# A change to a kernel

A Trainium2 kernel in raw Bass. Each change is traced through the code before it is run; then its result is given, and at the end why.

## The inputs

From the reference program:

~~~python
D_MODEL = 1024
BATCH = 1
SEQ = 512
DEPTH = 1
CTX_LEN = 256
GRID_W = 64
GLA_HEADS = 4
GLA_DK = 128
GLA_DV = 256
GLA_RANK = 16
GLA_TAU = 16.0
GLA_CHUNK = 64
GLA_QK = GLA_HEADS * GLA_DK
GLA_V = GLA_HEADS * GLA_DV
RET_HEADS = 4
RET_DK = 128
RET_DV = 256
RET_CHUNK = 128
RET_QK = RET_HEADS * RET_DK
RET_V = RET_HEADS * RET_DV
ROPE_BASE = 10000.0
N_GROUPS = 4
EXPERTS_PER_GROUP = 8
N_EXPERTS = N_GROUPS * EXPERTS_PER_GROUP
TOP_K = 2
EXPERT_FF = 256
MOE_BLOCK = 128
NORM_EPS = 1e-6
IN_SPLITS = (GLA_QK, GLA_QK, GLA_V, GLA_V, GLA_RANK, GLA_RANK,
             RET_QK, RET_QK, RET_V, RET_V, D_MODEL, D_MODEL)
IN_WIDTH = sum(IN_SPLITS)
PLE_DIM = 256
ROPE_THETA = 500000.0
EPS = 1e-6
NEG_INF = -1e30
MIX_WIDTH = D_MODEL
MLA_V_DIM = 64
MLA_NOPE_DIM = 64
MLA_ROPE_DIM = 32
MLA_QK_DIM = MLA_NOPE_DIM + MLA_ROPE_DIM
MLA_WIDTH = MIX_WIDTH // 2
MLA_HEADS = MLA_WIDTH // MLA_V_DIM
MLA_Q_RANK = 3 * D_MODEL // 8
MLA_KV_RANK = 4 * MLA_V_DIM
Q_BLOCK = 128
def setup_inputs(seed=0):
    out = dict(first_inputs(seed))
    for name, value in second_inputs(seed + 1).items():
        if name != "x":
            out[name + "_2"] = value
    return out
def setup_inputs(seed=0):
    import zlib
    import numpy as np
    out = dict(_drawn_inputs(seed))
    spreads = {}
    factors = {}
    for name, (base, spread) in spreads.items():
        noise = np.random.default_rng([zlib.crc32(name.encode()), seed]).standard_normal(out[name].shape)
        drawn = base * np.exp(spread * noise) if base else spread * noise
        out[name] = __import__('jax').numpy.asarray(drawn.astype(out[name].dtype))
    for name, factor in factors.items():
        out[name] = (out[name] * factor).astype(out[name].dtype)
    return out
~~~

## The kernel

This version passes the check below. Parts that the changes do not touch are left out, as marked.

~~~python
# ... lines 1 to 4 stand in the diff
F32 = mybir.dt.float32
U32 = mybir.dt.uint32
I32 = mybir.dt.int32
ALU = mybir.AluOpType
ACT = mybir.ActivationFunctionType
AX = mybir.AxisListType
P = 128
D = 1024
KD = D // P
S = 512
NT = S // P
CT = 256
NCT = CT // P
TOK = S + CT
NCH = TOK // P
WBLK = 512
# ... lines 21 to 33 left out
class Env:
    def __init__(self, nc, ctx, dram):
        self.nc, self.ctx, self.dram = nc, ctx, dram
        self.turns = [0] * 8
        self.tile_no = 0
        self.blocks = []
        self.block_tile = {}
        self.issued = 0
        self.used = 0
        self.shared = {}
        self.chained = 0
    def sb(self, name, shape, dt=F32):
        return self.ctx.enter_context(self.nc.sbuf_tensor(name, shape, dt))
    def sem(self, name):
        return self.ctx.enter_context(self.nc.semaphore(name))
    def again(self, name, n):
        if name not in self.shared:
            self.shared[name] = [self.sem(name), 0]
        sem, base = self.shared[name]
        self.shared[name][1] += n
        return sem, base
# ... lines 55 to 60 left out
    def tiles(self, n):
        return [self.tile() for _ in range(n)]
# ... lines 63 to 74 left out
def load_blocks(env, sp, ahead=2):
# ... lines 76 to 80 left out
        env.issued = b + 1
# ... lines 82 to 84 left out
class Chain:
    def __init__(self, env):
        self.env, self.sem = env, env.again("dve_chain", 0)[0]
    def __call__(self, eng, ins):
        ins.then_inc(self.sem, 1)
        self.env.chained += 1
        eng.wait_ge(self.sem, self.env.chained)
# ... lines 92 to 101 stand in the diff
def stage_modulation(env, rows):
    nc, dram = env.nc, env.dram
    tiles = env.tiles(12)
# ... lines 105 to 107 left out
    with ExitStack() as st:
        row = st.enter_context(nc.sbuf_tensor("ada_row", [2, 6 * D], F32))
# ... lines 110 to 113 left out
        with nc.Block() as block:
# ... lines 115 to 156 left out
            def _(pe):
# ... lines 158 to 174 left out
                for i, t in enumerate(t_bc):
                    bank_ready(env, pe, t)
                    at = (2 if i < 2 else 5) * D + (i % 2) * WBLK
# ... lines 178 to 183 left out
        self.env, self.src, self.nt, self.xn = env, src, nt, xn
# ... lines 185 to 188 left out
        self.inv_done, _ = env.again("norm_inv", 1)
# ... lines 190 to 208 left out
def stage_norm(env, name, src, parts, dst, store=None, made=None):
# ... lines 210 to 213 left out
        rows = made or NormRows(env, st, name, src, nt, st.enter_context(nc.sbuf_tensor(name + "_xn", [P, nt, D], F32)))
# ... lines 215 to 267 left out
    nc, dram = env.nc, env.dram
    hT = env.hT
# ... lines 270 to 276 left out
    for half in range(2):
        v_t.append([(t, env.tile()) for t in range(NCH)])
        b_v.append(env.take_block(v_t[half][-1][1]))
    lr_in, keep_set, e_done, ln_done, g_done, c_done = (
        env.sem(n) for n in ("lr_in", "keep_set", "gate_exp", "gate_ln", "gate_log", "gate_sum"))
# ... lines 282 to 285 left out
        gate = st.enter_context(nc.sbuf_tensor("gate_log", [P, 2 * H1, TOK], F32))
        ea = B.sum
        keep = st.enter_context(nc.sbuf_tensor("keep", [P, TOK], F32))
# ... lines 289 to 376 left out
    G = 1.0 / 16.0
# ... lines 378 to 390 left out
    arg_s, exp_s, mul_s, dec_s, zero_s, sq_s, rms_s, inv_s, nrm_s = (env.sem(n) for n in names)
    with ExitStack() as stk:
        T = lambda n, s: stk.enter_context(nc.sbuf_tensor("g_" + n, s, F32))
# ... lines 394 to 579 left out
    nc, hT = env.nc, env.hT
# ... lines 581 to 586 left out
    (mul_s, mul0), (y_s, _) = env.again("br_gated", KD), env.again("br_merged", 0 if first else KD)
    with ExitStack() as st:
        gate = st.enter_context(nc.sbuf_tensor(name + "_gate", [P, KD, S], F32))
# ... lines 590 to 640 left out
        rows = a.shape[0]
# ... lines 642 to 651 left out
    nc, hT, dram = env.nc, env.hT, env.dram
# ... lines 653 to 659 left out
    for half in range(2):
# ... lines 661 to 706 left out
def by_token(env, pe, t, n, w, i, lo=0):
# ... lines 708 to 713 left out
    nc, dram = env.nc, env.dram
# ... lines 715 to 717 left out
    in_s, kd_s, qd_s, bn_s, mv_s, rms_s, inv_s, nrm_s, o_s = (env.sem("rc_" + n) for n in (
        "in", "kd", "qd", "bn", "mv", "rms", "inv", "nrm", "o"))
    qdec_in = [env.sem(f"rc_qdec_in{i}") for i in range(2)]
    with ExitStack() as stk:
        T = lambda n, s: stk.enter_context(nc.sbuf_tensor("rc_" + n, s, F32))
# ... lines 723 to 869 left out
def stage_rownorm(env, name, dst, row_name, store=None, stored=None):
    nc = env.nc
    row_in, run16 = env.again("row_in", 16)
    sq_s, sq0 = env.again("row_sq", NT)
    rms_s, run = env.again("row_rms", 1)
    inv_s, _ = env.again("row_inv", 1)
# ... lines 876 to 878 left out
        row = st.enter_context(nc.sbuf_tensor(name + "_row", [P, D], F32))
# ... lines 880 to 914 left out
NE = NG * EPG
# ... lines 916 to 920 left out
PICKS = 2
EB = P // 2
LATER = (PICKS * S - PICKS) // EB + 1
NEB = NE + LATER
NB = NEB // 2
SLOT = 2
# ... lines 927 to 931 left out
    nc, dram = env.nc, env.dram
    t_lg, t_rank, t_rows = env.tile(), env.tile(), env.tile()
    in_s, exp_s, pair_s = (env.sem("rt_" + n) for n in ("in", "exp", "pair"))
    with ExitStack() as st:
        T = lambda n, s, d=F32: st.enter_context(nc.sbuf_tensor("rt_" + n, s, d))
        wr, br = T("w", [P, KD, NR]), T("b", [1, NR])
        idx = T("idx", [P, 2, NE])
        before, row_no, block_no = T("before", [P, P]), T("row_no", [P, ROWB]), T("block_no", [P, NB])
# ... lines 940 to 946 left out
        count, count_u, blocks, ends = T("count", [P, NE]), T("count_u", [P, NE], U32), T("blocks", [P, NE]), T("ends", [P, NE])
        starts, at = T("starts", [P, NE]), T("at", [P, NT, NE])
# ... lines 949 to 951 left out
        in_pair, place, unused = T("in_pair", [P, NB]), T("place", [P, NB]), T("unused", [P, NB])
        used, order_e = T("used", [P, LATER]), T("order_e", [P, NEB])
# ... lines 954 to 1089 left out
    nc, dram = env.nc, env.dram
    names = ("idx", "to", "rows_full", "xT_done", "gu_full", "silu_done", "hid_done", "hidT_full", "hidT_done", "dn_full", "y_done")
    idx_s, to_s, rows_full, xT_done, gu_full, silu_done, hid_done, hidT_full, hidT_done, dn_full, y_done = (
        env.sem("ex_" + n) for n in names)
# ... lines 1094 to 1098 left out
        T = lambda n, s, d=F32: st.enter_context(nc.sbuf_tensor("ex_" + n, s, d))
        idx, to = T("idx", [P, SLOT], U32), T("to", [P, SLOT], U32)
# ... lines 1101 to 1108 left out
        def after(i, s):
            return (i, s + 1) if s + 1 < SLOT else (i + 1, 0)
# ... lines 1111 to 1285 left out
    nc, dram = env.nc, env.dram
    got = [env.again(f"gathered{t}", 16 * PICKS)[0] for t in range(NT)]
# ... lines 1288 to 1292 left out
        T = lambda n, s: st.enter_context(nc.sbuf_tensor("es_" + n, s, F32))
# ... lines 1294 to 1345 left out
    nc, dram = env.nc, env.dram
# ... lines 1347 to 1397 left out
    nc, dram = env.nc, env.dram
# ... lines 1399 to 1407 left out
        T = lambda n, s: st.enter_context(nc.sbuf_tensor("le_" + n, s, F32))
# ... lines 1409 to 1487 left out
def stage_attention(env, M, o):
# ... lines 1489 to 1508 left out
    with ExitStack() as st:
        T = lambda n, s: st.enter_context(nc.sbuf_tensor("at_" + n, s, F32))
# ... lines 1511 to 1513 left out
        mx, nm, sums, inv = T("mx", [P, nu]), T("nm", [P, nu]), T("sums", [P, nu]), T("invs", [P, nu])
        with nc.Block() as block:
# ... lines 1516 to 1520 left out
            def _(v):
                v.wait_ge(mask_in, 16)
                for s in range(nu + 2):
                    if s < nu:
                        kind, hd, qt = units[s]
# ... lines 1526 to 1537 left out
                    if s >= 2:
                        u = s - 2
                        kind, hd, qt = units[u]
# ... lines 1541 to 1547 left out
            def _(act):
                for s in range(nu + 1):
                    if s < nu:
                        kind, hd, qt = units[s]
# ... lines 1552 to 1568 left out
            def _(pe):
                for s in range(nu + 2):
                    if s < nu:
                        kind, hd, qt = units[s]
# ... lines 1573 to 1588 left out
                    if s >= 2:
                        u = s - 2
                        kind, hd, qt = units[u]
# ... lines 1592 to 1604 left out
        T = lambda n, s: st.enter_context(nc.sbuf_tensor("mx_" + n, s, F32))
# ... lines 1606 to 1635 left out
PH = 8
PK = 128
HALF = 64
TK = 16
SLOTS = PH * TK
STAIRS = ((0, 1, 16, 0), (1, 3, 8, 16), (4, 4, 4, 40), (8, 8, 1, 56))
NCAND = 64
RING = 8
GT = 2
DT = NT - GT
DS = DT * P
PER = 2 * RING
TURNS = SLOTS // PER
STEP = 4
# ... lines 1650 to 1674 stand in the diff
        keys = T("keys", [P, PK])
        iota = T("iota", [P, TK])
        sc = T("sc", [P, 2, 2, PH, PK])
        rest = T("rest", [P, 2, PH, PK])
        v, ix, ixf = T("v", [P, 2, PH, TK]), T("ix", [P, 2, PH, TK], U32), T("ixf", [P, 2, PH, TK])
        cand, cand2 = T("cand", [P, PH, NCAND]), T("cand2", [P, PH, NCAND])
# ... lines 1681 to 1723 stand in the diff
            @block.tensor
            def _(pe):
                w = [block_view(env, pe, b) for b in blks]
                pe.wait_ge(in_s, 32)
# ... lines 1728 to 1743 left out
                def table(first, last):
                    for m in range(first, last):
                        tl = u_t[m]
                        pe.wait_ge(u_in[m % STEP], 16 * (m // STEP + 1))
                        project(env, pe, tl, env.ps[:, tl[0], 0:DS], u[:, m % STEP, :].rearrange("p (k i) -> p k i", k=KD), 0, P,
                                lambda k: env.hT[:, k, GT * P:S])
                queries(0)
# ... lines 1751 to 1760 stand in the diff
                    for hd, tl in enumerate(q_t[pair]):
                        product_done(env, act, tl)
                        nc.scalar.activation(qp[:, hd, 2 * pair * P:2 * (pair + 1) * P], env.ps[:, tl[0], 0:2 * P],
                                             ACT.Copy).then_inc(env.bank_free[tl[0]], 1)
                def key_scores(t):
                    if t >= 2:
                        act.wait_ge(top_s, t - 1)
# ... lines 1768 to 1774 left out
                def exponentials(t):
                    act.wait_ge(top_s, t + 1)
                    nc.scalar.activation(ex[:, t % 2], ex[:, t % 2], ACT.Exp).then_inc(exp_s, 1)
                def table(first, last):
                    for m in range(first, last):
                        if m >= STEP:
                            act.wait_ge(g_out[m % STEP], 16 * (m // STEP))
                        product_done(env, act, u_t[m])
                        nc.scalar.activation(g[:, m % STEP, :], env.ps[:, u_t[m][0], 0:DS], ACT.Gelu).then_inc(
                            env.bank_free[u_t[m][0]], 1)
                token_rows.on_scalar(act)
                queries(0)
# ... lines 1787 to 1810 stand in the diff
                    ve.wait_ge(exp_s, t + 1)
                    group(ve, [V.reduce_sum(sm[:, 0, :], ex[:, t % 2], axis=AX.X)])
                    group(ve, [V.reciprocal(sm[:, 1, :], sm[:, 0, :])])
                    group(ve, [V.tensor_tensor(gate[:, t, :].rearrange("p (h k) -> p h k", k=TK), ex[:, t % 2],
                                               sm[:, 1, :].unsqueeze(2).broadcast_to([P, PH, TK]), ALU.mult)])
                for t in range(NT):
# ... lines 1817 to 1846 left out
                    group(ve, [stt(place[:, 0], by4, -6.0, place[:, 0], ALU.add, ALU.max),
                               stt(runs[:, 1], runs[:, 0], 2.0, runs[:, 1], ALU.mult, ALU.max)])
# ... lines 1849 to 1878 stand in the diff
        env.sem("pd_" + n) for n in names)
    SCORE, OUT, CB, KT = [4, 5], [0, 1, 2, 3], [6, 7], [6, 7]
    u_blocks, v_blocks = dram["peer_uT"], dram["peer_v"].rearrange("(a b) d -> b a d", b=PK)
    uT = [env.wring[:, 0, s * D:(s + 1) * D] for s in range(STEP)]
    vr = [env.wring[:, 1, s * D:(s + 1) * D] for s in range(STEP)]
    def A(n):
        return env.hT[:, :, S + n * P:S + (n + 1) * P]
    def after(turn, s):
# ... lines 1887 to 1896 stand in the diff
        B = T("onehot", [P, 2, GRP, PB])
        C = T("coef_part", [P, 2, DS, PB])
        W = T("weighted", [P, 2, DS])
        with nc.Block() as block:
# ... lines 1901 to 1907 stand in the diff
                        sp.nop(nofuse=True)
# ... lines 1909 to 1915 stand in the diff
                        sp.nop(nofuse=True)
                        nc.sync.dma_start(uT[s], u_blocks[bass.ds(m, 1)].rearrange("o p n -> p (o n)")).then_inc(table_got[s], 16)
# ... lines 1918 to 1929 stand in the diff
                                                      ).then_inc(idx_s, 1)
                                pool.wait_ge(idx_s, 2 * (turn0 + i) + half + 1)
                                for r in range(RING):
                                    pool.wait_ge(used, n0 + r + 1)
                                    pool.nop(nofuse=True)
                                    nc.gpsimd.indirect_dma_start(
                                        ring[:, r, :], None, dram[table],
                                        bass.IndirectOffsetOnAxis(ap=idx[:, half, r:r + 1], axis=0)).then_inc(got[r], 16)
            @block.tensor
            def _(pe):
                def scores(turn, s):
                    pe.wait_ge(table_got[s], table0 + 32 * turn + 32)
                    for k in range(KD):
                        mm = nc.tensor.matmul(env.ps[:, SCORE[s % 2], 0:DS], uT[s][:, k * P:(k + 1) * P],
                                              env.hT[:, k, GT * P:S], start=(k == 0), stop=(k == KD - 1))
                    mm.then_inc(score_full, 1)
                def coefficients(part, i, s):
                    g = PB * part + STEP * i + s
                    pe.wait_ge(ab_done, 3 * g + 3)
                    pe.wait_ge(c_done, g + 1)
                    for j in range(GRP):
                        mm = nc.tensor.matmul(env.ps[:, CB[s % 2], j * PB:(j + 1) * PB], A(s % 2)[:, j, :], B[:, s % 2, j, :],
                                              start=True, stop=True)
                    mm.then_inc(c_full, 1)
                def outputs(turn, s, stop=False):
                    pe.wait_ge(w_done, STEP * turn + s + 1)
                    for n in range(2 * DT):
                        t, half = n // 2, n % 2
                        mm = nc.tensor.matmul(env.ps[:, OUT[n], :], W[:, s % 2, t * P:(t + 1) * P],
                                              vr[s][:, half * WBLK:(half + 1) * WBLK], start=False, stop=stop)
                    mm.then_inc(out_done, 1)
# ... lines 1961 to 1969 left out
                for b in OUT:
                    nc.tensor.matmul(env.ps[:, b, :], zeros[:], env.hT[:, 0, 0:S], start=True, stop=False)
                pe.wait_ge(keyT_done, 2)
# ... lines 1973 to 1989 stand in the diff
                        outputs(turn, s)
                for s in range(STEP):
                    if s + 1 < STEP:
                        scores(PARTS * TURNS - 1, s + 1)
                    outputs(PARTS * TURNS - 1, s, stop=(s + 1 == STEP))
            @block.scalar
            def _(act):
# ... lines 1997 to 2003 stand in the diff
                    act.wait_ge(c_full, 2 + PB * part + n + 1)
                    act.nop(nofuse=True)
                    nc.scalar.activation(C[:, part % 2, bass.ds(n * GRP, GRP), :],
                                         env.ps[:, CB[s % 2], 0:GRP * PB].rearrange("p (t m) -> p t m", t=GRP),
                                         ACT.Copy).then_inc(c_done, 1)
                act.sem_inc(c_done, 2)
                act.wait_ge(keyT_full, 2)
                nc.scalar.activation(keyT[:, 0:2, :], env.ps[:, KT[0], :].rearrange("p (k t) -> p k t", k=2),
                                     ACT.Copy).then_inc(keyT_done, 1)
                nc.scalar.activation(keyT[:, 2, :], env.ps[:, KT[1], 0:DS], ACT.Copy).then_inc(keyT_done, 1)
# ... lines 2014 to 2037 stand in the diff
                    n = STEP * i + s
                    v.wait_ge(c_full, PB * part + n + 1)
                    g, ts = PB * part + n, bass.ds(n * GRP, GRP)
                    nc.vector.tensor_tensor(B[:, s % 2], iota[:, part * PB:(part + 1) * PB].unsqueeze(1).broadcast_to([P, GRP, PB]),
                                            keyT[:, 1, ts].unsqueeze(2).broadcast_to([P, GRP, PB]), ALU.is_equal).then_inc(ab_done, 1)
                    nc.vector.tensor_tensor(A(s % 2), iota[:].unsqueeze(1).broadcast_to([P, GRP, PK]),
                                            keyT[:, 0, ts].unsqueeze(2).broadcast_to([P, GRP, PK]), ALU.is_equal).then_inc(ab_done, 1)
                    v.wait_ge(ab_done, 3 * g + 1)
                    nc.vector.tensor_tensor(B[:, s % 2], B[:, s % 2], keyT[:, 2, ts].unsqueeze(2).broadcast_to([P, GRP, PB]),
# ... lines 2047 to 2124 stand in the diff
                    nc.vector.tensor_tensor(env.h[:, t, cs], env.h[:, t, cs], env.ps[:, OUT[n], :], ALU.add).then_inc(sum_s, 1)
def stage_embedding(env):
    nc, dram = env.nc, env.dram
    g_t = [env.tiles(NT) for _ in range(2)]
    blks = [env.take_block(t[-1]) for t in g_t]
    in_s, in0 = env.again("proj_in", 16)
    with ExitStack() as st:
        T = lambda n, s: st.enter_context(nc.sbuf_tensor("pl_" + n, s, F32))
        gate = T("gate", [P, NT, D])
# ... lines 2134 to 2162 left out
class Bufs:
    pass
# ... lines 2165 to 2182 left out
        env.hctx = tok.enter_context(nc.sbuf_tensor("ctx_tok", [P, NCT, D], F32))
        xn = tok.enter_context(nc.sbuf_tensor("mix_xn", [P, NT + NCT, D], F32))
        src = lambda t: env.h[:, t, :] if t < NT else env.hctx[:, t - NT, :]
        rows = NormRows(env, tok, "mix", src, NT + NCT, xn)
# ... lines 2187 to 2194 left out
        B.sum, B.tot = A("gla_sum", [P, 2 * H1, TOK]), A("gla_tot", [P, 2 * H1, NCH])
# ... lines 2196 to 2209 left out
def first_experts(env):
# ... lines 2211 to 2214 left out
    with ExitStack() as own:
        E = Bufs()
        E.weight = own.enter_context(nc.sbuf_tensor("pick_weight", [P, PICKS, NT], F32))
        E.pos = own.enter_context(nc.sbuf_tensor("pick_row", [P, PICKS, NT], U32))
        E.row_token = own.enter_context(nc.sbuf_tensor("row_token", [P, NB], U32))
        E.row_place = own.enter_context(nc.sbuf_tensor("row_place", [P, NB], U32))
        E.later_used = own.enter_context(nc.sbuf_tensor("later_used", [P, LATER], I32))
        E.block_expert = own.enter_context(nc.sbuf_tensor("block_expert", [P, NEB], I32))
        E.y_set = env.sem("y_set")
        stage_router(env, E)
        stage_experts(env, E)
        E.proj = own.enter_context(nc.sbuf_tensor("ple_proj", [P, NT, D], F32))
        proj_stored = stage_expert_sum(env, E)
        stage_rownorm(env, "fin1", env.h, "norm_final", stored=proj_stored)
def second_block(env):
# ... lines 2230 to 2233 left out
    with ExitStack() as own:
# ... lines 2235 to 2238 left out
        with nc.sbuf_tensor("mla_c", [P, NT, QR + KVR], F32) as c:
# ... lines 2240 to 2248 left out
    with ExitStack() as own:
        rows = own.enter_context(nc.sbuf_tensor("mem_rows", [P, GT, SLOTS], U32))
# ... lines 2251 to 2258 stand in the diff
def program(nc, dram):
    with ExitStack() as ctx:
        env = Env(nc, ctx, dram)
        env.ps = ctx.enter_context(nc.psum_tensor("ps", [P, 8, WBLK], F32))
        env.bank_full = [env.sem(f"bank_full{b}") for b in range(8)]
        env.bank_free = [env.sem(f"bank_free{b}") for b in range(8)]
        env.w_loaded = [env.sem(f"w_loaded{b}") for b in range(2)]
        env.const_in, env.const_set, env.x_in = env.sem("const_in"), env.sem("const_set"), env.sem("x_in")
        env.ident = env.sb("ident", [P, P])
        env.cols = env.sb("cols", [P, NCOL])
        env.ones = env.sb("ones", [P, P])
        env.eps = env.sb("eps", [P, 1])
        env.ada = env.sb("ada", [P, 48, 2])
        env.gain = env.sb("gain", [P, 3, 8])
        env.gates = env.sb("gates", [P, 2, D])
        env.hT = env.sb("hT", [P, KD, TOK])
        env.h = env.sb("h_tok", [P, NT, D])
        env.wring = env.sb("wring", [P, 2, KD * WBLK])
# ... lines 2277 to 2295 left out
def constants():
# ... lines 2297 to 2302 left out
    for half, pos in enumerate((np.repeat(np.arange(S // 64), 64), np.tile(np.arange(64), S // 64))):
        cs, sn = rope_table(pos, inv, 1)
        for part in range(2):
# ... lines 2306 to 2327 left out
    for name, rows, width, first, rot in (("mla", QH, QH, NOPE, ROT), ("dil", P, DH, 0, DH // 4)):
        half = rot // 2
# ... lines 2330 to 2342 left out
    count = sum(((q - k) % dil == 0) & (abs(q - k) <= win // 2) for win, dil in ((128, 1), (512, 4), (2048, 16)))
# ... lines 2344 to 2349 left out
    place = np.zeros((P, NB), f)
# ... lines 2351 to 2397 left out
def kernel(**inputs):
# ... lines 2399 to 2401 left out
    arrays, dram = {}, {}
    for n, v in layout(inputs).items():
        arrays["in_" + n] = np.ascontiguousarray(v)
        dram[n] = nc.dram_tensor("in_" + n, v.shape, mybir.dt.from_np(v.dtype), kind="ExternalInput").ap()
# ... lines 2406 to 2412 stand in the diff
    return r.results[0]["out"].reshape(1, S, D)
~~~

## The check

Each version is built for the chip and then run in the instruction-level simulator with its race detector on. The run must end, and the outputs must be finite and agree with the reference within bounds. A version can fail by a data race, a semaphore race, a deadlock, NaN or inf, wrong values, a read of memory that it has not written, or a refusal by the build. The simulator fills memory that was never written with NaN and refuses most reads of bytes that still belong to an earlier tile.

## Change 1, to the kernel above

~~~diff
--- before.py
+++ after.py
@@ -1,4 +1,5 @@
 from contextlib import ExitStack
+import itertools
 import numpy as np
 import concourse.bass as bass
 from concourse import mybir
@@ -92,10 +93,13 @@
 class Group:
     def __init__(self, env):
         self.env, self.sem = env, env.again("dve_chain", 0)[0]
-    def __call__(self, eng, steps):
+    def __call__(self, eng, steps, then=None):
         for ins in steps:
             ins.then_inc(self.sem, 1)
             self.env.chained += 1
+        if then is not None:
+            for _ in range(FILL):
+                then()
         eng.wait_ge(self.sem, self.env.chained)
 def col(env, name, j=0, n=1):
     return env.cols[:, COL0[name] + j:COL0[name] + j + n]
@@ -1650,25 +1654,26 @@
 PARTS = 2 * GT
 PB = PK // PARTS
 GRP = KD
-MIDDLE = PB * 5 // 8
-EARLY = PB
-LATE = (SLOTS - EARLY) * RING // PB
-def stage_memory_route(env, rows, pairs, gate, xg):
+AHEAD = PARTS - 1
+FIRST = AHEAD * PB
+TABLE = (8, 36, 66)
+FILL = 2
+def stage_memory_route(env, rows, pairs, gate, xg, G):
     nc, dram = env.nc, env.dram
     pair_tiles = lambda: env.tiles(PH)
     score_tiles = lambda: [[env.tile() for half in range(2)] for hg in range(2)]
     q_t, s_t = [pair_tiles()], [score_tiles(), score_tiles()]
     q_t.append(pair_tiles())
+    u_t = env.tiles(TABLE[0])
     s_t.append(score_tiles())
-    u_t = env.tiles(MIDDLE)
+    u_t += env.tiles(TABLE[1] - TABLE[0])
     s_t.append(score_tiles())
-    u_t += env.tiles(PB - MIDDLE)
+    u_t += env.tiles(FIRST - TABLE[1])
     blks = [env.take_block(q_t[1][3]), env.take_block(q_t[1][7])]
-    rounds = PB // STEP
+    rounds = FIRST // STEP
     u_in = [env.again(f"table_in{n}", 16 * rounds)[0] for n in range(STEP)]
     g_out = [env.sem(f"pk_g_out{n}") for n in range(STEP)]
-    in_s, top_s, exp_s, place_s, match_s = (env.sem("pk_" + n) for n in (
-        "in", "top", "exp", "place", "match"))
+    in_s, top_s, exp_s, rows_s = (env.sem("pk_" + n) for n in ("in", "top", "exp", "rows"))
     with ExitStack() as st:
         T = lambda n, s, d=F32: st.enter_context(nc.sbuf_tensor("pk_" + n, s, d))
         qp = T("qp", [P, PH, S])
@@ -1681,43 +1686,45 @@
         top, pos = T("top", [P, PH, TK]), T("pos", [P, PH, TK], U32)
         ab, abf = T("ab", [P, 2, PH, TK], U32), T("abf", [P, 2, PH, TK])
         posf, runs, place = T("posf", [P, PH, TK]), T("runs", [P, 3, PH, TK]), T("place", [P, 2, PH, TK])
-        eq = T("eq", [P, 2, PH * TK, TK])
+        eq = (env.hT[:, :, S:].rearrange("p h (k j) -> p h k j", j=TK), T("eq", [P, PH, TK, TK])[:])
         pick = T("pick", [P, 2, PH * TK])
         ex, sm = T("ex", [P, 2, PH, TK]), T("sm", [P, 2, PH])
-        u, g = T("u", [P, STEP, D]), T("g", [P, STEP, DS])
-        row = T("row", [P, D])
+        u, g = T("u", [P, STEP, D]), env.gates[:, 0, :].rearrange("p (n i) -> p n i", n=STEP)
+        row = env.gates[:, 1, :]
         token_rows = NormRows(env, st, "ffn2_rows", lambda t: env.h[:, t, :], GT, xg)
         row_in, row0 = env.again("row_in", 16)
         row_done, done0 = env.again("row_done", GT)
-        flat = [P, PH * TK, TK]
+        grid = [P, PH, TK, TK]
         def match(a):
-            return nc.vector.tensor_tensor(eq[:, a], iota[:].unsqueeze(1).broadcast_to(flat),
-                                           place[:, a].rearrange("p h k -> p (h k)").unsqueeze(2).broadcast_to(flat), ALU.is_equal)
-        def number(E, a):
-            by_head = eq[:, a].rearrange("p (h k) j -> p h k j", k=TK)
-            return E.tensor_tensor(by_head, by_head, ixf[:, a].unsqueeze(2).broadcast_to([P, PH, TK, TK]), ALU.mult)
+            return nc.vector.tensor_tensor(eq[a], iota[:].unsqueeze(1).unsqueeze(1).broadcast_to(grid),
+                                           place[:, a].unsqueeze(3).broadcast_to(grid), ALU.is_equal)
+        def number(a):
+            return nc.vector.tensor_tensor(eq[a], eq[a], ixf[:, a].unsqueeze(2).broadcast_to(grid), ALU.mult)
         with nc.Block() as block:
             @block.gpsimd
             def _(pool):
-                for t in range(NT):
-                    pool.wait_ge(place_s, t + 1)
-                    number(nc.gpsimd, 1).then_inc(match_s, 1)
+                pool.wait_ge(rows_s, 1)
+                for n in range(SLOTS):
+                    if n >= RING:
+                        pool.wait_ge(G.used, n - RING + 1)
+                    nc.gpsimd.indirect_dma_start(G.ring[:, n % RING, :], None, dram["peer_u"], bass.IndirectOffsetOnAxis(
+                        ap=rows[:, 0, n:n + 1], axis=0)).then_inc(G.got[n % RING], 16)
             @block.sync
             def _(sp):
                 nc.sync.dma_start(keys[:], dram["peer_keys"]).then_inc(in_s, 16)
                 nc.sync.dma_start(iota[:], dram["iota16"]).then_inc(in_s, 16)
-                nc.sync.dma_start(row[:], dram["g_ffn_row"].broadcast_to([P, D])).then_inc(row_in, 16)
+                nc.sync.dma_start(row, dram["g_ffn_row"].broadcast_to([P, D])).then_inc(row_in, 16)
                 load_blocks(env, sp, 0)
                 def store(m):
                     evacuated(env, sp, u_t[m])
                     nc.sync.dma_start(dram["g_dram"][m], g[:, m % STEP, :]).then_inc(g_out[m % STEP], 16)
-                for m in range(PB):
+                for m in range(FIRST):
                     if m >= STEP:
                         product_done(env, sp, u_t[m - STEP])
                     nc.sync.dma_start(u[:, m % STEP, :], dram["peer_uT"][m]).then_inc(u_in[m % STEP], 16)
                     if m >= STEP:
                         store(m - STEP)
-                for m in range(PB - STEP, PB):
+                for m in range(FIRST - STEP, FIRST):
                     store(m)
                 for n in range(STEP):
                     sp.wait_ge(g_out[n], 16 * rounds)
@@ -1751,10 +1758,11 @@
                 key_scores(0)
                 key_scores(1)
                 queries(1)
+                table(0, TABLE[0])
                 key_scores(2)
-                table(0, MIDDLE)
+                table(TABLE[0], TABLE[1])
                 key_scores(3)
-                table(MIDDLE, PB)
+                table(TABLE[1], FIRST)
             @block.scalar
             def _(act):
                 def queries(pair):
@@ -1787,24 +1795,35 @@
                 key_scores(0)
                 key_scores(1)
                 queries(1)
+                table(0, TABLE[0])
                 exponentials(0)
                 key_scores(2)
-                table(0, MIDDLE // 2)
+                table(TABLE[0], TABLE[1])
                 exponentials(1)
-                table(MIDDLE // 2, MIDDLE)
                 key_scores(3)
+                table(TABLE[1], TABLE[2])
                 exponentials(2)
-                table(MIDDLE, PB)
+                table(TABLE[2], FIRST)
                 exponentials(3)
             @block.vector
             def _(ve):
                 V = nc.vector
-                group = Group(env)
+                chain = Group(env)
+                dots = itertools.count()
+                def dot():
+                    n = next(dots)
+                    if n < SLOTS:
+                        ve.wait_ge(G.got[n % RING], G.got0[n % RING] + 16 * (n // RING) + 16)
+                        V.tensor_tensor_reduce(G.ring[:, n % RING, :], G.ring[:, n % RING, :], xg[:, 0, :], 1.0, 0.0,
+                                               ALU.mult, ALU.add, G.coef[:, n:n + 1]).then_inc(G.used, 1)
+                def group(eng, steps):
+                    chain(eng, steps, dot if gathering else None)
+                gathering = False
                 token_rows.on_vector(ve)
                 ve.wait_ge(token_rows.done, token_rows.done0 + GT)
                 ve.wait_ge(row_in, row0 + 16)
                 for t in range(GT):
-                    V.tensor_tensor(xg[:, t, :], xg[:, t, :], row[:], ALU.mult).then_inc(row_done, 1)
+                    V.tensor_tensor(xg[:, t, :], xg[:, t, :], row, ALU.mult).then_inc(row_done, 1)
                 ve.wait_ge(in_s, 32)
                 halves = [(half, hd) for half in range(2) for hd in range(PH)]
                 def finish(t):
@@ -1849,30 +1868,32 @@
                     group(ve, [stt(place[:, 0], posf[:], -48.0, place[:, 0], ALU.add, ALU.max),
                                stt(runs[:, 2], runs[:, 1], 4.0, runs[:, 2], ALU.mult, ALU.max)])
                     group(ve, [V.tensor_tensor(place[:, 1], posf[:], runs[:, 2], ALU.subtract)])
-                    match(1).then_inc(place_s, 1)
-                    group(ve, [match(0)])
-                    group(ve, [number(V, 0)])
-                    ve.wait_ge(match_s, t + 1)
-                    group(ve, [V.reduce_sum(pick[:, a, :], eq[:, a], axis=AX.X) for a in range(2)])
+                    group(ve, [match(a) for a in range(2)])
+                    group(ve, [number(a) for a in range(2)])
+                    group(ve, [V.reduce_sum(pick[:, a, :].rearrange('p (h k) -> p h k', k=TK), eq[a], axis=AX.X) for a in range(2)])
                     if t < GT:
                         group(ve, [V.scalar_tensor_tensor(pick[:, 0, :], pick[:, 0, :], float(PK), pick[:, 1, :],
                                                           ALU.mult, ALU.add)])
                         group(ve, [V.tensor_copy(rows[:, t, :], pick[:, 0, :])])
+                        if t == 0:
+                            ve.sem_inc(rows_s, 1)
+                            gathering = True
                     else:
                         group(ve, [V.tensor_copy(pairs[:, t - GT], pick[:])])
                     if t >= 1:
                         finish(t - 1)
                 finish(NT - 1)
-def stage_memory(env, rows, pairs, gate, xg):
+                for _ in range(SLOTS):
+                    dot()
+def stage_memory(env, rows, pairs, gate, xg, G):
     nc, dram = env.nc, env.dram
-    assert PB == TURNS * STEP == DS // GRP and PER % STEP == 0 and EARLY // RING + PB // RING == TURNS
-    got, got0 = zip(*(env.again(f"gathered{r}", 16 * 2 * GT * SLOTS // RING) for r in range(RING)))
+    assert PB == TURNS * STEP == DS // GRP
+    got, got0, used, ring, coef = G.got, G.got0, G.used, G.ring, G.coef
     table_got, table0 = [], 0
     for n in range(STEP):
         sem, table0 = env.again(f"table_in{n}", 32 * PK // STEP)
         table_got.append(sem)
-    used, idx_s, dot_s, act_s, coef_s, sum_s = (env.sem("pm_" + n) for n in (
-        "used", "idx", "dot", "gelu", "coef", "sum"))
+    idx_s, dot_s, act_s, coef_s, sum_s = (env.sem("pm_" + n) for n in ("idx", "dot", "gelu", "coef", "sum"))
     names = ("const", "zero", "keyT_full", "keyT_done", "score_full", "gelu_done", "w_done", "out_done", "ab_done",
              "c_full", "c_done")
     const_in, zero_s, keyT_full, keyT_done, score_full, gelu_done, w_done, out_done, ab_done, c_full, c_done = (
@@ -1887,10 +1908,8 @@
         return (turn, s + 1) if s + 1 < STEP else (turn + 1, 0)
     with ExitStack() as st:
         T = lambda n, s, d=F32: st.enter_context(nc.sbuf_tensor("pm_" + n, s, d))
-        ring = T("ring", [P, RING, D])
         idx = T("idxs", [P, 2, RING], U32)
-        dots = T("dots", [P, LATE])
-        coef = T("coefs", [P, SLOTS])
+        dots = T("dots", [P, 5 * RING])
         acc = T("acc", [P, 2, D])
         iota, zeros = T("iota", [P, PK]), T("zeros", [P, P])
         keyT = T("keyT", [P, 3, DS])
@@ -1901,7 +1920,7 @@
             @block.sync
             def _(sp):
                 nc.sync.dma_start(iota[:], dram["row_numbers"]).then_inc(const_in, 16)
-                with sp.Fori(0, TURNS) as i:
+                with sp.Fori(0, AHEAD * TURNS) as i:
                     for s in range(STEP):
                         m = STEP * i + s
                         sp.wait_ge(out_done, STEP - 1 + m)
@@ -1909,7 +1928,7 @@
                         nc.sync.dma_start(W[:, s % 2, :], dram["g_dram"][bass.ds(m, 1)].rearrange("o p n -> p (o n)")
                                           ).then_inc(table_got[s], 16)
                         nc.sync.dma_start(vr[s], v_blocks[bass.ds(m, 1)].rearrange("o p n -> p (o n)")).then_inc(table_got[s], 16)
-                with sp.Fori(TURNS, PARTS * TURNS) as i:
+                with sp.Fori(AHEAD * TURNS, PARTS * TURNS) as i:
                     for s in range(STEP):
                         m = STEP * i + s
                         sp.wait_ge(out_done, m + 1)
@@ -1918,12 +1937,11 @@
                         nc.sync.dma_start(vr[s], v_blocks[bass.ds(m, 1)].rearrange("o p n -> p (o n)")).then_inc(table_got[s], 16)
             @block.gpsimd
             def _(pool):
-                for t in range(GT):
-                    for ph, table in enumerate(("peer_u", "peer_v")):
-                        turn0 = (2 * t + ph) * TURNS
+                for ph, (t, table) in enumerate(((0, "peer_v"), (1, "peer_u"), (1, "peer_v"))):
+                        turn0 = ph * TURNS
                         with pool.Fori(0, TURNS) as i:
                             for half in range(2):
-                                n0 = (turn0 + i) * PER + half * RING
+                                n0 = SLOTS - RING + (turn0 + i) * PER + half * RING
                                 pool.wait_ge(used, n0 + 1)
                                 pool.nop(nofuse=True)
                                 nc.gpsimd.tensor_copy(idx[:, half, :], rows[:, t, bass.ds(i * PER + half * RING, RING)]
@@ -1973,17 +1991,12 @@
                 with pe.Fori(0, TURNS) as i:
                     for s in range(STEP):
                         coefficients(0, i, s)
-                with pe.Fori(0, TURNS) as i:
-                    for s in range(STEP):
-                        outputs(i, s)
-                        coefficients(1, i, s)
-                scores(TURNS, 0)
-                for part in range(1, PARTS - 1):
+                for part in range(AHEAD):
                     with pe.Fori(0, TURNS) as i:
                         for s in range(STEP):
-                            scores(*after(part * TURNS + i, s))
                             outputs(part * TURNS + i, s)
                             coefficients(part + 1, i, s)
+                scores(AHEAD * TURNS, 0)
                 with pe.Fori((PARTS - 1) * TURNS, PARTS * TURNS - 1) as turn:
                     for s in range(STEP):
                         scores(*after(turn, s))
@@ -1997,7 +2010,7 @@
                 def gelu(turn, s):
                     m = STEP * turn + s
                     act.wait_ge(out_done, STEP + m - 1)
-                    act.wait_ge(score_full, m - PB + 1)
+                    act.wait_ge(score_full, m - FIRST + 1)
                     nc.scalar.activation(W[:, s % 2, :], env.ps[:, SCORE[s % 2], 0:DS], ACT.Gelu).then_inc(gelu_done, 1)
                 def keep(part, i, s):
                     n = STEP * i + s
@@ -2014,24 +2027,21 @@
                 with act.Fori(0, TURNS) as i:
                     for s in range(STEP):
                         keep(0, i, s)
-                for part in range(PARTS):
-                    if 1 <= part < PARTS - 1:
+                nc.scalar.activation(coef[:], coef[:], ACT.Gelu).then_inc(act_s, 1)
+                for part in range(AHEAD):
+                    if part:
                         act.wait_ge(w_done, PB * part)
-                    last = part == PARTS - 1
-                    with act.Fori(0, TURNS - 1 if last else TURNS) as i:
+                    with act.Fori(0, TURNS) as i:
                         for s in range(STEP):
-                            if part:
-                                gelu(*after(part * TURNS + i, s))
-                            if not last:
-                                keep(part + 1, i, s)
-                    if part == 0:
-                        gelu(TURNS, 0)
-                    if last:
-                        for s in range(1, STEP):
-                            gelu(PARTS * TURNS - 1, s)
-                    if part % 2 == 0:
-                        act.wait_ge(dot_s, 1 + (part // 2 + 1) * TURNS)
-                        nc.scalar.activation(coef[:], coef[:], ACT.Gelu).then_inc(act_s, 1)
+                            keep(part + 1, i, s)
+                gelu(AHEAD * TURNS, 0)
+                act.wait_ge(dot_s, 5)
+                nc.scalar.activation(coef[:], coef[:], ACT.Gelu).then_inc(act_s, 1)
+                with act.Fori(AHEAD * TURNS, PARTS * TURNS - 1) as turn:
+                    for s in range(STEP):
+                        gelu(*after(turn, s))
+                for s in range(1, STEP):
+                    gelu(PARTS * TURNS - 1, s)
             @block.vector
             def _(v):
                 def one_hot(part, i, s):
@@ -2047,78 +2057,79 @@
                                             ALU.mult).then_inc(ab_done, 1)
                 def weigh(part, i, s):
                     n = STEP * i + s
-                    if part == 0:
-                        v.wait_ge(table_got[s], table0 + 32 * i + 32)
+                    if part < AHEAD:
+                        v.wait_ge(table_got[s], table0 + 32 * (part * TURNS + i) + 32)
                     else:
-                        v.wait_ge(gelu_done, PB * (part - 1) + n + 1)
+                        v.wait_ge(gelu_done, n + 1)
                     nc.vector.tensor_tensor(W[:, s % 2, :], W[:, s % 2, :], C[:, part % 2, :, bass.ds(n, 1)].rearrange("p t o -> p (t o)"),
                                             ALU.mult).then_inc(w_done, 1)
-                v.sem_inc(used, RING)
                 v.sem_inc(dot_s, 1)
                 nc.vector.memset(zeros[:], 0.0).then_inc(zero_s, 1)
                 v.wait_ge(const_in, 16)
                 v.wait_ge(keyT_done, 2)
-                def dot(t, fills, n):
-                    r = n % RING
-                    v.wait_ge(got[r], got0[r] + 16 * (fills + n // RING) + 16)
-                    nc.vector.tensor_tensor_reduce(ring[:, r, :], ring[:, r, :], xg[:, t, :], 1.0, 0.0,
+                def dot(k, k0, n):
+                    r = (k0 + n) % RING
+                    v.wait_ge(got[r], got0[r] + 16 * ((k0 + n) // RING + k) + 16)
+                    nc.vector.tensor_tensor_reduce(ring[:, r, :], ring[:, r, :], xg[:, 1, :], 1.0, 0.0,
                                                    ALU.mult, ALU.add, dots[:, n:n + 1]).then_inc(used, 1)
-                def keep_dots(fills, at, n):
-                    v.wait_ge(used, RING * (fills + 1) + n)
-                    nc.vector.tensor_copy(coef[:, bass.ds(at, n)], dots[:, 0:n]).then_inc(dot_s, 1)
-                with v.Fori(0, EARLY // RING) as i:
-                    v.wait_ge(dot_s, i + 1)
-                    for n in range(RING):
-                        one_hot(0, RING // STEP * i + n // STEP, n % STEP)
-                        dot(0, i, n)
-                    keep_dots(i, i * RING, RING)
-                v.wait_ge(c_done, 2 + PB)
-                with v.Fori(0, PB // RING) as i:
-                    fills = EARLY // RING + LATE // RING * i
-                    v.wait_ge(dot_s, EARLY // RING + i + 1)
-                    for n in range(LATE):
-                        m = n // (LATE // RING)
-                        if n % (LATE // RING) == 0:
-                            weigh(0, RING // STEP * i + m // STEP, m % STEP)
-                            one_hot(1, RING // STEP * i + m // STEP, m % STEP)
-                        dot(0, fills, n)
-                    keep_dots(fills, EARLY + i * LATE, LATE)
-                for t in range(GT):
-                    turn0 = 2 * t * TURNS
-                    if t >= 1:
-                        v.wait_ge(c_done, 2 + PB * (2 * t + 1))
-                        with v.Fori(0, TURNS) as i:
-                            v.wait_ge(dot_s, t * TURNS + i + 1)
-                            for n in range(PER):
-                                if n % (PER // STEP) == 0:
-                                    weigh(2 * t, i, n // (PER // STEP))
-                                    one_hot(2 * t + 1, i, n // (PER // STEP))
-                                dot(t, 2 * (turn0 + i), n)
-                            keep_dots(2 * (turn0 + i), i * PER, PER)
+                def add(k, k0, at, n):
+                    r = (k0 + n) % RING
+                    v.wait_ge(got[r], got0[r] + 16 * ((k0 + n) // RING + k) + 16)
+                    v.wait_ge(used, k0 + RING * k + n - 1)
+                    nc.vector.scalar_tensor_tensor(acc[:, n % 2, :], ring[:, r, :], coef[:, bass.ds(at + RING * k + n, 1)],
+                                                   acc[:, n % 2, :], ALU.mult, ALU.add).then_inc(used, 1)
+                def keep_dots(k, k0, at, n):
+                    v.wait_ge(used, k0 + RING * k + n)
+                    nc.vector.tensor_copy(coef[:, bass.ds(at + RING * k, n)], dots[:, 0:n]).then_inc(dot_s, 1)
+                def coefficients(t):
                     v.wait_ge(act_s, t + 1)
                     nc.vector.tensor_tensor(coef[:], coef[:], gate[:, t, :], ALU.mult).then_inc(coef_s, 1)
                     if t >= 1:
                         v.wait_ge(sum_s, 2 * t)
                     nc.vector.memset(acc[:], 0.0).then_inc(coef_s, 1)
                     v.wait_ge(coef_s, 2 * (t + 1))
-                    v.wait_ge(c_done, 2 + PB * (2 * t + 2))
-                    turn1 = turn0 + TURNS
-                    with v.Fori(0, TURNS) as i:
-                        for n in range(PER):
-                            r = n % RING
-                            if n % (PER // STEP) == 0:
-                                weigh(2 * t + 1, i, n // (PER // STEP))
-                                if t + 1 < GT:
-                                    one_hot(2 * t + 2, i, n // (PER // STEP))
-                            v.wait_ge(got[r], got0[r] + 32 * (turn1 + i) + 16 * (n // RING) + 16)
-                            v.wait_ge(used, RING + (turn1 + i) * PER + n - 1)
-                            nc.vector.scalar_tensor_tensor(acc[:, n % 2, :], ring[:, r, :], coef[:, bass.ds(i * PER + n, 1)],
-                                                           acc[:, n % 2, :], ALU.mult, ALU.add).then_inc(used, 1)
-                    v.wait_ge(used, RING + (turn1 + TURNS) * PER)
+                def sums(t, total):
+                    v.wait_ge(used, total)
                     for half in range(2):
                         if half:
                             v.wait_ge(sum_s, 2 * t + 1)
                         nc.vector.tensor_tensor(env.h[:, t, :], env.h[:, t, :], acc[:, half, :], ALU.add).then_inc(sum_s, 1)
+                def dense(part, i, s):
+                    weigh(part, i, s)
+                    if part + 1 < PARTS:
+                        one_hot(part + 1, i, s)
+                def adding(part, turn0, turns, unroll, per, k0, at):
+                    with v.Fori(0, turns // unroll) as i:
+                        for n in range(unroll * per):
+                            if n % (per // STEP) == 0:
+                                q = n // (per // STEP)
+                                dense(part, turn0 + unroll * i + q // STEP, q % STEP)
+                            add(unroll * per // RING * i, k0, at, n)
+                coefficients(0)
+                with v.Fori(0, TURNS) as i:
+                    for s in range(STEP):
+                        one_hot(0, i, s)
+                v.wait_ge(c_done, 2 + PB)
+                adding(0, 0, TURNS, 2, 12, SLOTS, 0)
+                v.wait_ge(c_done, 2 + 2 * PB)
+                adding(1, 0, TURNS // 2, 2, 8, SLOTS + 96, 96)
+                sums(0, 2 * SLOTS)
+                def dotting(part, turn0, turns, unroll, total, k0, at, kept):
+                    with v.Fori(0, turns // unroll) as i:
+                        v.wait_ge(dot_s, kept + i)
+                        blocks = unroll * STEP
+                        for q in range(blocks):
+                            dense(part, turn0 + unroll * i + q // STEP, q % STEP)
+                            for n in range(q * total // blocks, (q + 1) * total // blocks):
+                                dot(total // RING * i, k0, n)
+                        keep_dots(total // RING * i, k0, at, total)
+                dotting(1, TURNS // 2, TURNS // 2, 2, 24, 2 * SLOTS, 0, 1)
+                v.wait_ge(c_done, 2 + 3 * PB)
+                dotting(2, 0, TURNS, 4, 40, 2 * SLOTS + 48, 48, 3)
+                coefficients(1)
+                v.wait_ge(c_done, 2 + 4 * PB)
+                adding(3, 0, TURNS, 1, PER, 3 * SLOTS, 0)
+                sums(1, 4 * SLOTS)
                 v.wait_ge(out_done, STEP + PK)
                 for n in range(2 * DT):
                     t, cs = GT + n // 2, slice((n % 2) * WBLK, (n % 2 + 1) * WBLK)
@@ -2251,8 +2262,13 @@
         pairs = own.enter_context(nc.sbuf_tensor("mem_pairs", [P, DT, 2, SLOTS], F32))
         gate = own.enter_context(nc.sbuf_tensor("mem_gate", [P, NT, SLOTS], F32))
         xg = own.enter_context(nc.sbuf_tensor("mem_x", [P, GT, D], F32))
-        stage_memory_route(env, rows, pairs, gate, xg)
-        stage_memory(env, rows, pairs, gate, xg)
+        G = Bufs()
+        G.ring = own.enter_context(nc.sbuf_tensor("mem_ring", [P, RING, D], F32))
+        G.coef = own.enter_context(nc.sbuf_tensor("mem_coef", [P, SLOTS], F32))
+        G.used = env.sem("mem_used")
+        G.got, G.got0 = zip(*(env.again(f"gathered{r}", 16 * 2 * GT * SLOTS // RING) for r in range(RING)))
+        stage_memory_route(env, rows, pairs, gate, xg, G)
+        stage_memory(env, rows, pairs, gate, xg, G)
     stage_norm(env, "ple", tok, [(0, NT, gain("g_ple"), None)], env.hT)
     stage_embedding(env)
     stage_rownorm(env, "fin2", env.h, "g_final_row", env.dram["out"])
@@ -2406,7 +2422,7 @@
     dram["out"] = nc.dram_tensor("out", (S, D), F32, kind="ExternalOutput").ap()
     dram["xn_dram"] = nc.dram_tensor("xn_dram_out", (S, D), F32, kind="ExternalOutput").ap()
     dram["p_dram"] = nc.dram_tensor("p_dram_out", (S, D), F32, kind="ExternalOutput").ap()
-    dram["g_dram"] = nc.dram_tensor("g_dram_out", (PB, P, DS), F32, kind="ExternalOutput").ap()
+    dram["g_dram"] = nc.dram_tensor("g_dram_out", (FIRST, P, DS), F32, kind="ExternalOutput").ap()
     dram["y_dram"] = nc.dram_tensor("y_dram_out", (NB * ROWB, D), F32, kind="ExternalOutput").ap()
     program(nc, dram)
     r = run(nc, [arrays], core_ids=[0])
~~~

### Trace

1. Hunks in order.
   - Import of `itertools`.
   - `Group` gains `then`, called `FILL` = 2 times between the increments and the wait on `dve_chain`.
   - Constants: PARTS = 4, PB = 32, AHEAD = 3, FIRST = 96. `MIDDLE`, `EARLY`, `LATE` go.
   - Route: 96 table products, `eq[0]` in `env.hT[:, :, S:]`, `g` and `row` in `env.gates`. GpSimd now gathers 128 `peer_u` rows into `G.ring`, gated by `rows_s` and `G.used`. DVE fills gaps with `dot()`.
   - `stage_memory`: `ring`, `coef`, `used`, `got` come from `G`; `dots` is 40 columns. SP bounds and pool offsets `n0` change. PE, ACT and DVE schedules are rewritten.
   - `second_block` allocates `G`; `g_dram` has 96 blocks.

2. Route gathers. Gather n writes slot n % 8 after `G.used >= n - 7`, which dot n-8 supplies. Gather 8 waits for 1 and gather 127 for 120. Dot n waits for `got0 + 16 * (n // 8) + 16`, and dot 127 for base + 256. Each slot has one transfer in flight, so partial counts cannot mix. `rows_s` is raised after the `rows` copy's group wait. The final `for _ in range(SLOTS)` drains all 128 dots, so `used` ends at 128.

3. Does `gathering` reach `group`? Both names belong to the same enclosing `_`, so the closure sees the later `True`. The counter stops emitting at 128. `xg[:, 0]` is written on DVE with `row_done`, long before dot 0; any wait on `row_done` is in left-out lines.

4. Borrowed memory. `g` is 4 × 256 = 1024 columns of `gates[:, 0]`, and `row` is 1024 of `gates[:, 1]`: exact fits. `hT[:, :, S:]` is 8 × 256 columns, rearranged to 8 × 16 × 16, so `match` and `number` have three free dimensions. The queries and the table read only `hT` columns below S. No printed line of the second block reads the old gates. `eq` on DVE replaces GpSimd, and both instructions of each group are waited for before `number` and `reduce_sum`.

5. Space in the route, per partition.
   - Printed globals: 512 + 512 + 4 + 384 + 96 + 8192 + 24576 + 16384 + 32768 = 83428.
   - Memory tensors: 1024 + 2048 + 2048 + 8192 + 32768 + 512 = 46592.
   - `pk_` tensors: 16384 + 512 + 64 + 16384 + 8192 + 3072 + 4096 + 1024 + 2048 + 3072 + 8192 + 1024 + 1024 + 64 + 16384 = 81536.
   - The sum is 211556 of about 212992 (208 KiB; the Trainium skill's SBUF page gives 224 less 16 for scratch).
   
   `cols` and the `NormRows` temporaries are left out, so about 1,200 bytes must hold them. This is a real risk that the printed lines do not settle.

6. Table counts. `u_in` reaches 16 × 24 = 384, which becomes `table0`. SP loads `g_dram` for m = 0..95 and `peer_uT` for 96..127, with 32 per turn and slot. `weigh` for part < 3 waits for `table0 + 32 * (part * 8 + i) + 32`, consistent. For part 3 it waits for `gelu_done >= n + 1`, matching `score_full - FIRST`.

7. Pool in `stage_memory`. The first `n0` is 120. Slot r waits for `used >= 121 + r`, which is fill 128 + r minus 7, correct. The last phase starts at `turn0 = 16`, with fill 384. `idx_s` counts to 48.

8. DVE counts, taken alone.
   - `adding(0, ...)`: 4 trips of 24 adds, k = 3i. The wait on `used` is 127 + j for add j, so the add two earlier on the same `acc` half is done. `got` uses fill 16 + 3i + n // 8.
   - `adding(1, ...)`: 2 trips of 16 give columns 96..127; `sums(0, 256)` agrees.
   - `dotting(1, ...)`: 2 trips of 24, `dot_s` waits 1 and 2. `dotting(2, ...)`: 2 trips of 40, waits 3 and 4, columns 48..127. `dot_s` ends at 5, which ACT awaits.
   - `adding(3, ...)`: 8 trips of 16; `sums(1, 512)` agrees.

9. Start of `stage_memory` across engines. DVE raises `dot_s`, clears `zeros`, waits for `const_in` and `keyT_done`, and reaches `coefficients(0)`. That begins with `v.wait_ge(act_s, t + 1)`, hence `act_s >= 1`. Only afterwards come the loop and `one_hot(0, i, s)`. Who raises `act_s` to 1?

   ACT raises it with `nc.scalar.activation(coef[:], coef[:], ACT.Gelu).then_inc(act_s, 1)`. That line stands after `with act.Fori(0, TURNS) as i:` with all 32 `keep(0, i, s)`. The first, `keep(0, 0, 0)`, has `act.wait_ge(c_full, 2 + PB * part + n + 1)`, so it waits for 3.

10. Can `c_full` reach 3 without DVE? PE's `coefficients(0, 0, 0)` raises it after `pe.wait_ge(ab_done, 3 * g + 3)`, hence `ab_done >= 3`. The printed increments of `ab_done` are the three in `one_hot`, all on DVE behind step 9's wait. A preset of `ab_done` is ruled out by its use: `v.wait_ge(ab_done, 3 * g + 1)` must mean that the g-th `B` write is complete. The lead of 2 in `c_full` opens the first two `one_hot` calls (waits 1 and 2) but does not meet 3, since `keep` adds that 2 to its threshold. ACT's `sem_inc(c_done, 2)` lets PE past `c_done >= 1` but not past `ab_done`.

11. Is there another way out? The only other `act_s` increment follows `wait_ge(dot_s, 5)`, still later on ACT. `keyT_done` is raised before the keep loop, so DVE reaches its blocked wait. No branch skips `coefficients(0)`, and each instruction stream proceeds in program order. The cycle is DVE (`act_s` 1) → ACT (`c_full` 3) → PE (`ab_done` 3) → DVE. The old code put the `act_s` wait after `one_hot(0)` had run, so its order did not close this cycle.

12. Ranking. The three-engine cycle at the start of `stage_memory` holds on every schedule. Ahead of it stands only the tight SBUF total of step 5, a possible build refusal that the printed lines do not establish. The gather ring and later counts agree. The forecast is that the route finishes and the memory stage stops with its first one-hot blocks never made.

Verdict before the run: it deadlocks (chance of passing: 3 in 100).

### Result

The version deadlocked.

~~~text
DeadlockException: Deadlock detected!
simulate(): machine quiescent with 7 timeline(s) still parked — deadlock:
  Core 0: DVE waits for ACT, ACT waits for PE, PE waits for DVE.
  The program has branches, so an instruction said to be still to come may never run.
  Core 0: DVE is stuck at I-13509 (TensorTensor, kernel.py:2086): pm_gelu (Sem238) is 0 and must be >= 1. ACT I-13227 (Activation, kernel.py:2030) would add 1, but comes 18 instructions after I-13172, where ACT is stuck; 1 more instruction would add to it.
  Core 0: ACT is stuck at I-13172 (EventSemaphore, just before kernel.py:2019): pd_c_full (Sem250) is 2 and must be >= 3. PE I-12649 (Matmult, kernel.py:1969) would add 1, but comes 8 instructions after I-12640, where PE is stuck; 15 more instructions would add to it.
  Core 0: PE is stuck at I-12640 (RegisterAlu, just before kernel.py:1969): pd_ab_done (Sem249) is 0 and must be >= 3. DVE I-13522 (TensorTensor, kernel.py:2051) would add 1, but comes 6 instructions after I-13509, where DVE is stuck; 131 more instructions would add to it.
  Core 0: PL is stuck at I-12242 (EventSemaphore, just before kernel.py:1947): mem_used (Sem219) is 128 and must be >= 129. DVE I-13702 (TensorScalarPtr, kernel.py:2079) would add 1, but comes 54 instructions after I-13509, where DVE is stuck; 119 more instructions would add to it.
  ... the rest is left out
~~~

## Trying a fix

Steps 9 to 11 found this cycle: DVE's `pm_gelu` >= 1 is `act_s` in `coefficients(0)`, ACT's `pd_c_full` >= 3 is `keep(0, 0, 0)`, PE's `pd_ab_done` >= 3 needs `one_hot`. Pool's `mem_used` 129 follows. Running the `one_hot(0, i, s)` loop first restores the old order.

~~~diff
--- before.py
+++ after.py
@@ -2106,8 +2106,8 @@
                                 dense(part, turn0 + unroll * i + q // STEP, q % STEP)
                             add(unroll * per // RING * i, k0, at, n)
-                coefficients(0)
                 with v.Fori(0, TURNS) as i:
                     for s in range(STEP):
                         one_hot(0, i, s)
+                coefficients(0)
                 v.wait_ge(c_done, 2 + PB)
                 adding(0, 0, TURNS, 2, 12, SLOTS, 0)
~~~

The 32 `one_hot(0, i, s)` calls need only `c_full` and the finished `keyT`, so PE and ACT drain part 0 and ACT then raises `act_s`. No count or allocation changes. Pool can fill all eight slots while `used` is 128, and the adds release it later. The remaining risk is a race or wrong value in the adding and dotting phases, which this run had not reached; their recounted waits agree. Chance of passing: 84 in 100.

The patched version passed the check.

The run confirms that the cycle is gone and that the later phases pass the check; the patched version was not run on a chip. The patch cures the fault by reordering DVE alone. `coefficients(0)` no longer precedes the one-hot loop. ACT's Gelu could instead move ahead of its keep loop, which this run did not test. "need only `c_full`" omits `v.wait_ge(ab_done, 3 * g + 1)`, met by DVE's own `B` write.

## Why change 1 failed

The deciding rule, from code and message, is that each engine's stream waits in program order, so an increment that stands behind a blocked wait cannot meet a wait on which that blocked wait itself depends. In the kernel before the change, `one_hot(0, ...)` ran with the early dots, ahead of the first `act_s` wait. No simulator artefact is involved: the same semaphore cycle would hang a chip (not run).

The trace in hindsight. The cause named is the real one, and steps 9 and 10 decided it. The patched version passed with only the DVE order changed, which bears them out.

The SBUF total in step 5 recounts to 211556, leaving about 1,200 bytes. Its open doubt is settled for the build, since the program was built and simulated. Step 7's threshold agrees with the Pool line of the message.

Step 10's "A preset of `ab_done` is ruled out" was an inference with PE lines left out; the message's value confirms it. Step 4's claim about the queries' columns rested partly on left-out lines. The later counts of steps 7 and 8 were not reached by the failing run; the patched version keeps those lines and passed.

To carry over. When a wait on another engine is moved ahead of a loop, list what the increment that meets it stands behind on its own engine, and follow those waits back to see whether they need the loop just postponed.
